# Reworked opening of the first value projection: split first loads across two DMA queues, a dedicated first weight granule, shorter warm-up, and a new column layout for the transposed input

A Trainium2 kernel in Tile, reviewed for correctness before it was run.

## The reference

~~~python
import math
import jax, jax.numpy as jnp
from jax import lax
import numpy as np
D_MODEL = 1024
BATCH = 1
SEQ = 512
DEPTH = 2
D_BRANCH = 512
D_MIX = 3 * D_BRANCH
A_HEADS = 4
A_QK_DIM = 64
A_V_DIM = 2 * A_QK_DIM
A_QK_COLS = A_HEADS * 2 * A_QK_DIM
A_V_COLS = A_HEADS * A_V_DIM
B_HEADS = 4
B_QK_DIM = 64
B_V_DIM = 128
B_QK_COLS = B_HEADS * B_QK_DIM
B_V_COLS = B_HEADS * B_V_DIM
RET_CHUNK = 128
ROPE_BASE = 10000.0
C_GROUPS = 4
C_GROUP_DIM = D_BRANCH // C_GROUPS
POOL_WINDOWS = (2, 4, 8, 16)
NUM_BUCKETS = 32
MAX_DISTANCE = 128
Q_BLOCK = 128
EPS = 1e-6
COLUMN_SIZES = (A_QK_COLS, A_QK_COLS, A_V_COLS, D_BRANCH,
                B_QK_COLS, B_QK_COLS, B_V_COLS, D_BRANCH,
                D_BRANCH, D_BRANCH)
D_IN = 2 * A_QK_COLS + A_V_COLS + 2 * B_QK_COLS + B_V_COLS + 4 * D_BRANCH
kernel_name = "hybrid_diffattn_retention_pool_encoder"
def rmsnorm(x, w):
    xf = x.astype(jnp.float32)
    y = xf * lax.rsqrt(jnp.mean(xf * xf, axis=-1, keepdims=True) + EPS)
    return (y * w.astype(jnp.float32)).astype(x.dtype)
def t5_bucket(rel):
    half = NUM_BUCKETS // 2
    max_exact = half // 2
    ret = jnp.where(rel > 0, half, 0)
    n = jnp.abs(rel)
    nf = jnp.maximum(n, 1).astype(jnp.float32)
    large = max_exact + (jnp.log(nf / max_exact) / math.log(MAX_DISTANCE / max_exact)
                         * (half - max_exact)).astype(jnp.int32)
    large = jnp.minimum(large, half - 1)
    return ret + jnp.where(n < max_exact, n, large)
def diff_attention(q, k, v, rel_bias, lam, lam_init, subln_w):
    B_, S_ = q.shape[0], q.shape[1]
    nb = S_ // Q_BLOCK
    scale = A_QK_DIM ** -0.5
    k_pos = jnp.arange(S_, dtype=jnp.int32)
    qb = q.reshape(B_, nb, Q_BLOCK, A_HEADS, 2, A_QK_DIM).transpose(1, 0, 2, 3, 4, 5)
    bias_table = rel_bias.astype(jnp.float32)
    def block(args):
        q_blk, i = args
        q_pos = i * Q_BLOCK + jnp.arange(Q_BLOCK, dtype=jnp.int32)
        bias = bias_table[t5_bucket(k_pos[None, :] - q_pos[:, None])]
        bias = bias.transpose(2, 0, 1)[None, :, None]
        logits = jnp.einsum('bqhmd,bkhmd->bhmqk', q_blk, k).astype(jnp.float32) * scale + bias
        p = jax.nn.softmax(logits, axis=-1)
        attn = p[:, :, 0] - lam * p[:, :, 1]
        return jnp.einsum('bhqk,bkhd->bqhd', attn.astype(v.dtype), v)
    o = lax.map(block, (qb, jnp.arange(nb, dtype=jnp.int32)))
    o = o.transpose(1, 0, 2, 3, 4).reshape(B_, S_, A_HEADS, A_V_DIM)
    o = rmsnorm(o, subln_w) * (1.0 - lam_init)
    return o.reshape(B_, S_, A_V_COLS)
def rotary(t):
    S_, d = t.shape[1], t.shape[-1]
    half = d // 2
    theta = 1.0 / (ROPE_BASE ** jnp.linspace(0.0, 1.0, half, dtype=jnp.float32))
    ang = jnp.arange(S_, dtype=jnp.float32)[:, None] * theta[None, :]
    cos = jnp.cos(ang)[None, :, None, :]
    sin = jnp.sin(ang)[None, :, None, :]
    t1, t2 = t[..., :half], t[..., half:]
    return jnp.concatenate([t1 * cos - t2 * sin, t1 * sin + t2 * cos], axis=-1)
def retention_dir(q, k, v, log_gamma, strict):
    B_, H, S_, dk = q.shape
    dv = v.shape[-1]
    C = RET_CHUNK
    nc = S_ // C
    idx = jnp.arange(C, dtype=jnp.float32)
    diff = idx[:, None] - idx[None, :]
    mask = (diff > 0) if strict else (diff >= 0)
    decay_intra = jnp.where(mask[None], jnp.exp(log_gamma[:, None, None] * jnp.maximum(diff, 0.0)[None]), 0.0)
    q_dec = jnp.exp(log_gamma[:, None] * (idx + 1.0)[None])[:, :, None]
    k_dec = jnp.exp(log_gamma[:, None] * (C - 1.0 - idx)[None])[:, :, None]
    chunk_dec = jnp.exp(log_gamma * C)[:, None, None]
    qc = q.reshape(B_, H, nc, C, dk).transpose(2, 0, 1, 3, 4)
    kc = k.reshape(B_, H, nc, C, dk).transpose(2, 0, 1, 3, 4)
    vc = v.reshape(B_, H, nc, C, dv).transpose(2, 0, 1, 3, 4)
    def step(R, inp):
        qi, ki, vi = inp
        inner = jnp.einsum('bhnd,bhmd->bhnm', qi, ki) * decay_intra
        out = (jnp.einsum('bhnm,bhmv->bhnv', inner, vi)
               + jnp.einsum('bhnd,bhdv->bhnv', qi * q_dec, R))
        R = R * chunk_dec + jnp.einsum('bhmd,bhmv->bhdv', ki * k_dec, vi)
        return R, out
    R0 = jnp.zeros((B_, H, dk, dv), jnp.float32)
    _, o = lax.scan(step, R0, (qc, kc, vc))
    return o.transpose(1, 2, 0, 3, 4).reshape(B_, H, S_, dv)
def retention(q, k, v, decay_logit):
    B_, S_ = q.shape[0], q.shape[1]
    qf = rotary(q.astype(jnp.float32))
    kf = rotary(k.astype(jnp.float32)) * (B_QK_DIM ** -0.5)
    qf = qf.transpose(0, 2, 1, 3)
    kf = kf.transpose(0, 2, 1, 3)
    vf = v.astype(jnp.float32).transpose(0, 2, 1, 3)
    log_gamma = jax.nn.log_sigmoid(decay_logit.astype(jnp.float32))
    fwd = retention_dir(qf, kf, vf, log_gamma[0], False)
    bwd = retention_dir(jnp.flip(qf, 2), jnp.flip(kf, 2), jnp.flip(vf, 2), log_gamma[1], True)
    o = fwd + jnp.flip(bwd, 2)
    o = o * lax.rsqrt(jnp.mean(o * o, axis=-1, keepdims=True) + EPS)
    return o.transpose(0, 2, 1, 3).reshape(B_, S_, B_V_COLS).astype(v.dtype)
def multiscale_pool(u, pool_w, pool_scale):
    B_, S_ = u.shape[0], u.shape[1]
    uf = u.astype(jnp.float32)
    cs = jnp.concatenate([jnp.zeros_like(uf[:, :1]), jnp.cumsum(uf, axis=1)], axis=1)
    pos = jnp.arange(S_, dtype=jnp.int32)
    outs = []
    for g, w in enumerate(POOL_WINDOWS):
        lo_c, hi_c = g * C_GROUP_DIM, (g + 1) * C_GROUP_DIM
        lo = jnp.clip(pos - w // 2, 0, S_)
        hi = jnp.clip(pos + (w - w // 2), 0, S_)
        window_sum = cs[:, hi, lo_c:hi_c] - cs[:, lo, lo_c:hi_c]
        count = (hi - lo).astype(jnp.float32)[None, :, None]
        outs.append(window_sum / count - uf[:, :, lo_c:hi_c])
    pooled = jnp.stack(outs, axis=2)
    y = jnp.einsum('bsgc,gcd->bsgd', pooled, pool_w.astype(jnp.float32)).reshape(B_, S_, D_BRANCH)
    return (y * pool_scale.astype(jnp.float32)).astype(u.dtype)
def hybrid_layer(x, layer_idx, norm_w, w_in, diff_lambda, diff_subln_w, ret_decay_logit,
                 pool_w, pool_scale, w_out, rel_bias):
    B_, S_ = x.shape[0], x.shape[1]
    h = rmsnorm(x, norm_w)
    proj = jnp.einsum('bsd,de->bse', h, w_in)
    splits = [int(s) for s in np.cumsum(COLUMN_SIZES)[:-1]]
    aq, ak, av, ag, bq, bk, bv, bg, cu, cg = jnp.split(proj, splits, axis=-1)
    lam_init = 0.8 - 0.6 * math.exp(-0.3 * layer_idx)
    lf = diff_lambda.astype(jnp.float32)
    lam = jnp.exp(jnp.sum(lf[0] * lf[1])) - jnp.exp(jnp.sum(lf[2] * lf[3])) + lam_init
    o_a = diff_attention(aq.reshape(B_, S_, A_HEADS, 2, A_QK_DIM),
                         ak.reshape(B_, S_, A_HEADS, 2, A_QK_DIM),
                         av.reshape(B_, S_, A_HEADS, A_V_DIM),
                         rel_bias, lam, lam_init, diff_subln_w)
    o_a = o_a * jax.nn.silu(ag)
    o_b = retention(bq.reshape(B_, S_, B_HEADS, B_QK_DIM),
                    bk.reshape(B_, S_, B_HEADS, B_QK_DIM),
                    bv.reshape(B_, S_, B_HEADS, B_V_DIM),
                    ret_decay_logit)
    o_b = o_b * jax.nn.silu(bg)
    o_c = multiscale_pool(cu, pool_w, pool_scale) * jax.nn.silu(cg)
    mixed = jnp.concatenate([o_a, o_b, o_c], axis=-1)
    return x + jnp.einsum('bse,ed->bsd', mixed, w_out)
def setup_inputs(seed: int = 0) -> dict:
    key = jax.random.key(seed)
    ks = jax.random.split(key, 11)
    x = jax.random.normal(ks[0], (BATCH, SEQ, D_MODEL), jnp.float32)
    norm_w = 1.0 + 0.05 * jax.random.normal(ks[1], (DEPTH, D_MODEL), jnp.float32)
    w_in = jax.random.normal(ks[2], (DEPTH, D_MODEL, D_IN), jnp.float32) * D_MODEL ** -0.5
    diff_lambda = 0.1 * jax.random.normal(ks[3], (DEPTH, 4, A_QK_DIM), jnp.float32)
    diff_subln_w = 1.0 + 0.05 * jax.random.normal(ks[4], (DEPTH, A_V_DIM), jnp.float32)
    e = jnp.stack([5.0 + jnp.arange(B_HEADS, dtype=jnp.float32),
                   5.5 + jnp.arange(B_HEADS, dtype=jnp.float32)])
    ret_decay_logit = (jnp.log(jnp.power(2.0, e) - 1.0)[None]
                       + 0.05 * jax.random.normal(ks[5], (DEPTH, 2, B_HEADS), jnp.float32))
    pool_w = jax.random.normal(ks[6], (DEPTH, C_GROUPS, C_GROUP_DIM, C_GROUP_DIM), jnp.float32) * C_GROUP_DIM ** -0.5
    pool_scale = 0.5 + 0.1 * jax.random.normal(ks[7], (DEPTH, D_BRANCH), jnp.float32)
    w_out = jax.random.normal(ks[8], (DEPTH, D_MIX, D_MODEL), jnp.float32) * D_MIX ** -0.5
    rel_bias = 0.1 * jax.random.normal(ks[9], (NUM_BUCKETS, A_HEADS), jnp.float32)
    final_norm_w = 1.0 + 0.05 * jax.random.normal(ks[10], (D_MODEL,), jnp.float32)
    return {'x': x, 'norm_w': norm_w, 'w_in': w_in, 'diff_lambda': diff_lambda,
            'diff_subln_w': diff_subln_w, 'ret_decay_logit': ret_decay_logit,
            'pool_w': pool_w, 'pool_scale': pool_scale, 'w_out': w_out,
            'rel_bias': rel_bias, 'final_norm_w': final_norm_w}
def reference(x, norm_w, w_in, diff_lambda, diff_subln_w, ret_decay_logit,
              pool_w, pool_scale, w_out, rel_bias, final_norm_w):
    h = x
    for l in range(DEPTH):
        h = hybrid_layer(h, l, norm_w[l], w_in[l], diff_lambda[l], diff_subln_w[l],
                         ret_decay_logit[l], pool_w[l], pool_scale[l], w_out[l], rel_bias)
    return rmsnorm(h, final_norm_w)
_drawn_inputs = setup_inputs
def setup_inputs(seed=0):
    import zlib
    import numpy as np
    out = dict(_drawn_inputs(seed))
    spreads = {}
    factors = {'diff_lambda': 4.214, 'diff_subln_w': 3.336}
    for name, (base, spread) in spreads.items():
        noise = np.random.default_rng([zlib.crc32(name.encode()), seed]).standard_normal(out[name].shape)
        drawn = base * np.exp(spread * noise) if base else spread * noise
        out[name] = __import__('jax').numpy.asarray(drawn.astype(out[name].dtype))
    for name, factor in factors.items():
        out[name] = (out[name] * factor).astype(out[name].dtype)
    return out
~~~

## The kernel before

This version passed the check below.

Parts that the change does not touch are left out, as marked.

~~~python
import math
from contextlib import ExitStack
import numpy as np
import concourse.bass as bass
import concourse.tile as tile
from concourse import mybir
from concourse._compat import with_exitstack
F32 = mybir.dt.float32
F32R = mybir.dt.float32r
AF = mybir.ActivationFunctionType
ALU = mybir.AluOpType
AX = mybir.AxisListType
P = 128
S = 512
D = 1024
KD = D // P
NT = S // P
DEPTH = 2
EPS = 1e-6
WINDOWS = (2, 4, 8, 16)
AQ, AK, AV, AG, BQ, BK, BV, BG, CU, CG = 0, 512, 1024, 1536, 2048, 2304, 2560, 3072, 3584, 4096
WBUFS = 5
PADL = 8
START = "k0 k1 k2 k3 k4 k5 x0 k6 x2 k7 I x3 x1 R V"
UW = PADL + S + 8
HALF = (slice(0, 512), slice(512, 1024))
ORDERS = [
    "bv t1 cu2 cg2 t0 cu0 bg0 bqk0 bg1 B0 B1 bg2 bqk1 Cy2 cu1 qk1 bg3 B3 cg0 t2 cg3 cg1 B2 cu3 Cy3 Cy0 ag1 ag0 av qk0 A1 Cy1 A0 oRT0 ag3 qk3 ag2 Am0 qk2 oT1 A3 Am1 Am3 oRS1 A2 oS0 oU1 Am2 oU0 oPQ0 oPQ1",
    "bv cu1 bg0 bqk0 cg0 cu3 bg1 cu0 Cy0 cg3 B0 bqk1 B1 qk1 cu2 qk0 bg3 B3 Cy3 cg2 cg1 bg2 B2 Cy2 ag0 Cy1 ag1 oT0 qk2 av A1 oS0 ag2 qk3 A2 oT1 Am2 A0 ag3 oU0 A3 Am0 oR0 Am3 Am1 oU1 oPQ0 oPQRS1",
]
ORDERS = [o.split() for o in ORDERS]
def weight_granules():
    out = []
    for l in range(DEPTH):
        for u in ORDERS[l]:
            if u in ("bv", "av"):
                out += [("w_in", l, (256 * g, BV if u == "bv" else AV), (2, 512)) for g in range(4)]
                continue
            kind, i = u[:-1], int(u[-1])
            if kind in ("bg", "ag", "cu", "cg"):
                out.append(("w_in", l, (0, {"bg": BG, "ag": AG, "cu": CU, "cg": CG}[kind] + i * P), (8, P)))
            elif kind in ("bqk", "qk"):
                out += [("w_in", l, (0, c + i * P), (8, P)) for c in ((BQ, BK) if kind == "bqk" else (AQ, AK))]
            elif kind[0] == "o":
                out += [("w_out", l, ("PQRSTU".index(c) * 256, 512 * i), (2, 512)) for c in kind[1:]]
    return out
PAIRS = {"P": ("A", 0), "Q": ("A", 2), "R": ("B", 0), "S": ("B", 2), "T": ("C", 0), "U": ("C", 2)}
HIGH = {"A": 3620, "Am": 380, "B": 3200, "t": -30, "av": 200, "qk": 60, "o": 110, "bqk": 80, "Cy": 2480, "cu": 0, "bg": 40, "cg": 20, "ag": -80}
def _axes(text):
    out, group = [], None
    for w in text.replace("(", " ( ").replace(")", " ) ").split():
        if w == "(":
            group = []
        elif w == ")":
            out.append(group)
            group = None
        elif group is not None:
            group.append(w)
        else:
            out.append([w])
    return out
class View:
    def __init__(self, base, p0, p1, idx, steps):
        self.base, self.p0, self.p1, self.idx, self.steps = base, p0, p1, idx, steps
    def __getitem__(self, key):
        key = key if isinstance(key, tuple) else (key,)
        a, b, _ = key[0].indices(self.p1 - self.p0)
        return View(self.base, self.p0 + a, self.p0 + b, self.idx[key[1:]], self.steps + (("get", key),))
    def bitcast(self, dt):
        return View(self.base, self.p0, self.p1, self.idx, self.steps + (("bitcast", dt),))
    def rearrange(self, pattern, **sizes):
        if self.base.space == "dram":
            return View(self.base, self.p0, self.p1, self.idx, self.steps + (("rearrange", pattern, sizes),))
        lhs, rhs = (_axes(t) for t in pattern.split("->"))
        dims = {}
        for group, n in zip(lhs[1:], self.idx.shape):
            known = 1
            for g in group:
                known *= sizes.get(g, 1)
            for g in group:
                dims[g] = sizes.get(g, n // known)
        flat = [g for group in lhs[1:] for g in group]
        want = [g for group in rhs[1:] for g in group]
# ... lines 84 to 90 left out
    def spread(self, n):
        return View(self.base, self.p0, self.p1, np.repeat(self.idx[..., None], n, -1), self.steps + (("spread", n),))
    def mask(self):
        if self.base.space == "dram":
            return 1
        m = np.zeros(self.base.free, np.uint8)
        m[self.idx.reshape(-1)] = 1
        return int.from_bytes(np.packbits(m).tobytes(), "big")
    def resolve(self):
        t = self.base.real
        for step in self.steps:
            if step[0] == "get":
                t = t[step[1]]
            elif step[0] == "bitcast":
# ... lines 105 to 114 left out
class Base:
    def __init__(self, space, tag, shape, bufs, dt):
        self.space, self.tag, self.shape, self.bufs, self.dt = space, tag, list(shape), bufs, dt
        self.free = math.prod(shape[1:])
# ... lines 119 to 123 left out
LATENCY = {("PE", "PE"): 0, ("DVE", "DVE"): 127, ("ACT", "ACT"): 0, ("POOL", "POOL"): 60, ("SP", "SP"): 0,
# ... lines 125 to 127 left out
class Recorder:
    def __init__(self):
        self.ops, self.boost, self.unit = [], 0, ""
        for name, engine in (("tensor", "PE"), ("vector", "DVE"), ("scalar", "ACT"), ("gpsimd", "POOL"), ("sync", "SP")):
            setattr(self, name, _Engine(self, name, engine))
    def tile(self, space, tag, shape, bufs, dt):
        b = Base(space, tag, shape, bufs, dt)
        return View(b, 0, shape[0], np.arange(b.free).reshape(shape[1:]), ())
    def add(self, name, engine, method, args, kw):
        op = Op()
        op.engine, op.method, op.args, op.kw = engine, (name, method), args, kw
# ... lines 139 to 172 left out
    def schedule(self):
# ... lines 174 to 179 left out
        for op in self.ops:
            op.nb = len(op.bases)
            for b in op.bases:
                if id(b) not in tile_ops:
                    tile_ops[id(b)] = []
                    fifo.setdefault(b.tag, []).append((b, tile_ops[id(b)]))
                    slots.setdefault(b.tag, [(0, i, {}) for i in range(b.bufs)])
                tile_ops[id(b)].append(op)
        heads = {t: 0 for t in fifo}
        free = {e: 584 for e in ("PE", "DVE", "ACT", "POOL", "SP")}
        pools = {e: [] for e in free}
        bus, queue, order = 0, [], []
        def enable(op):
            if op.need == 0 and op.nb == 0:
                pools[op.engine].append(op)
        def grant(tag):
            q = fifo[tag]
            while heads[tag] < len(q) and slots[tag]:
                b, ops = q[heads[tag]]
                slots[tag].sort(key=lambda s: s[:2])
                _, b.slot, last = slots[tag].pop(0)
                heads[tag] += 1
                for op in ops:
                    for e, t in last.items():
                        op.ready = max(op.ready, t + latency(e, op.engine))
                    op.nb -= 1
                    enable(op)
        for tag in fifo:
            grant(tag)
        def ready(op):
            t = op.ready
            for b in op.banks:
                for e, end in b.last.items():
                    if e != op.engine:
                        t = max(t, end + latency(e, op.engine))
            return t
        for op in self.ops:
            op.banks = [b for b in op.bases if b.space == "psum"]
        while len(order) < len(self.ops):
            best = None
            for e, pl in pools.items():
                if pl:
                    t = max(free[e], min(ready(op) for op in pl))
                    if best is None or t < best[0]:
                        best = (t, e)
            assert best is not None, "the order of the units leaves every engine waiting"
            t, e = best
            pl = pools[e]
            op = min((o for o in pl if ready(o) <= t + SLACK[e]), key=lambda o: o.prio)
            pl.remove(op)
            start = max(t, ready(op))
            op.start = start
            free[e] = start + op.hold
            if e == "SP":
                bus = max(bus, start + 1100) + op.time
                op.end = bus + 908
                queue.append(op.end)
                if len(queue) >= QUEUE:
                    free[e] = max(free[e], queue[-QUEUE])
            else:
                op.end = start + op.time
            order.append(op)
            for b in op.bases:
                b.left -= 1
                b.last[e] = max(b.last.get(e, 0), op.end)
                if b.left == 0:
                    slots[b.tag].append((max(b.last.values()), b.slot, b.last))
                    grant(b.tag)
            for u in op.users:
                u.need -= 1
                u.ready = max(u.ready, op.end + latency(e, u.engine))
                enable(u)
        self.span = max(op.end for op in order)
        return order
class _Engine:
    def __init__(self, rec, name, engine):
        self._rec, self._name, self._engine = rec, name, engine
    def __getattr__(self, method):
        return lambda *args, **kw: self._rec.add(self._name, self._engine, method, args, kw)
WARM = 16
QUEUE = 8
FINE = 2
SLACK = {"PE": 0, "DVE": 80, "ACT": 40, "POOL": 0, "SP": 0}
def cost(engine, method, args, kw):
    out = args[0]
    n = out.idx.size if isinstance(out, View) else 0
    psum = any(isinstance(a, View) and a.base.space == "psum" for a in args)
    if engine == "PE":
        if method == "transpose":
            return 109, 109
        f32 = args[1].base.dt == F32 and not any(s[0] == "bitcast" for s in args[1].steps)
        if f32:
            return 2 * 110 + 4 * n * 0.417, 2 * 110 + 4 * n * 0.417
        t = max(107, n * 0.417) + 2.5
        return t, t
    if engine == "POOL" and method == "dma_start":
        return (3000 if out.base.space == "dram" else 5500), 600
    if engine == "SP":
        nbytes = (out.p1 - out.p0) * n * 4 if isinstance(out, View) and out.base.space != "dram" else P * D * 4
        if isinstance(out, View) and out.base.space == "dram":
            nbytes = 16384
        return nbytes / 360.0, 475
    if engine == "DVE":
        if method == "tensor_tensor":
            t = 1.041 * n + 69
        elif method == "scalar_tensor_tensor":
            t = 1.041 * n + (130 if isinstance(args[2], View) else 69)
        elif method == "tensor_scalar":
            t = (1.17 if psum else 0.64) * n + 69
        elif method == "tensor_copy":
            t = (1.04 if psum else 0.521) * n + 68
        elif method == "reciprocal":
            t = 6.2 * n + 69
        elif method == "memset":
            t = 9
        else:
            t = 1.041 * max(n, 2) + 75
        return t, t
    if engine == "ACT":
        t = 0.833 * n + (52 if psum else 94)
        for k in ("bias", "scale"):
            t += 93 * isinstance(kw.get(k), View)
        t += 93 * ("accum_out" in kw)
        return t, t
    if method == "tensor_tensor" and kw["op"] == ALU.pow:
        return 300 + 164 * n, 300 + 164 * n
    if method == "tensor_tensor":
        return 60 + 2.2 * n, 60 + 2.2 * n
    return 60 + 1.3 * n, 60 + 1.3 * n
def record(ins: dict, out: bass.AP):
    nc = Recorder()
    x_d = ins["x"][0]
    def sb(tag, shape, bufs=1, dt=F32, name=None):
        return nc.tile("sb", tag, shape, bufs, dt)
    def bank(tag, bufs):
        return nc.tile("psum", tag, [P, S], bufs, F32)
    def pj():
        return bank("pj", 3)
    def lgp():
        return bank("lg", 2)
    def tpp():
        return bank("tp", 2)
    def ovp():
        return bank("ov", 1)
    def soft():
        return sb("soft", [P, S], 4)
    def ttile(shape=(P, 1024), dt=F32):
        return sb("T", shape, 4, dt)
    def mixed(tag):
        return sb(tag, [P, 2, S], 4, F32R)
    xt = [[sb(f"x{t}{half}", [P, 512]) for half in range(2)] for t in range(NT)]
    def load_bcast(row):
        t = ttile()
        nc.sync.dma_start(t, row.partition_broadcast(P))
        return t
    def load_x(t):
        for half in range(2):
            nc.sync.dma_start(xt[t][half], x_d[t * P:(t + 1) * P, HALF[half]])
    neghalf = sb("neghalf", [P, 4])
    nc.vector.memset(neghalf, -0.5)
    nc.scalar.copy(sb("st", [P, 4], 4), neghalf)
    ident = sb("ident", [P, P])
    ones = sb("u", [P, UW], 1, F32R)[:, 0:P]
    onesf = sb("T", [P, 1024], 4)[:, 0:P]
    nc.vector.memset(onesf, 1.0)
    nc.vector.tensor_copy(ones, onesf)
    granules = [(i, shape) for i, (_, _, _, shape) in enumerate(weight_granules())]
    wt = []
    wstate = [0]
    def emit_granule(parts=1):
        at, (nk, nc_) = granules[len(wt)]
        shp = [P, nk, nc_]
        src = ins["wg"][at].rearrange("p (k c) -> p k c", k=nk)
        raw = sb("wraw", shp, 2)
        hi = sb("wh", shp, WBUFS, F32R)
        lo = sb("wl", shp, WBUFS, F32R)
        n = shp[1] // parts
        for i in range(parts):
            k = slice(i * n, (i + 1) * n)
            was, nc.boost = nc.boost, HIGH.get("w", 0)
            nc.sync.dma_start(raw[:, k, :], src[:, k, :])
            split(hi[:, k, :], lo[:, k, :], raw[:, k, :])
            nc.boost = was
        wt.append((hi, lo))
    def take(n):
        i = wstate[0]
        wstate[0] += n
        while len(wt) < min(i + WBUFS, len(granules)):
            emit_granule()
        return wt[i:i + n]
    def split(dh, dl, src):
        nc.scalar.copy(dh, src)
        nc.vector.tensor_tensor(dl, src, dh.bitcast(F32), op=ALU.subtract)
    stats = {}
    def square(t, half, junk, part=None):
        if half == 0:
            stats[t] = sb("st", [P, 4], 4)
        st = stats[t]
        c = slice(0, 512) if part is None else part
        at = half if c.stop == 512 else 3
        nc.scalar.activation(junk, xt[t][half][:, c], AF.Square, scale=1.0 / math.sqrt(D), accum_out=st[:, at:at + 1])
        if half == 0:
            nc.vector.tensor_scalar(st[:, 0:1], st[:, 0:1], EPS, None, op0=ALU.add)
        elif c.stop < 512:
            nc.vector.tensor_tensor(st[:, 0:1], st[:, 0:1], st[:, 3:4], op=ALU.add)
        else:
            nc.vector.tensor_scalar(st[:, 1:2], st[:, 1:2], st[:, 0:1], None, op0=ALU.add)
            nc.gpsimd.tensor_tensor(st[:, 2:3], st[:, 1:2], neghalf[:, 0:1], op=ALU.pow)
    def scaled(t, wb, dst, half):
        c = HALF[half]
        nc.vector.scalar_tensor_tensor(dst[:, c], xt[t][half], stats[t][:, 2:3], wb[:, c], op0=ALU.mult, op1=ALU.mult)
    def transpose4(src):
        tp = tpp()
        for j in range(4):
            nc.tensor.transpose(tp[:, j * P:(j + 1) * P], src[:, j * P:(j + 1) * P], ident)
        return tp.rearrange("p (j c) -> p j c", j=4)
    def norm_tile(t, wb, hh, hl):
        xs = ttile()
        if t not in stats:
# ... lines 399 to 402 left out
        for b in range(2):
            tv = transpose4(xs[:, HALF[b]])
            split(hh[:, b * 4:b * 4 + 4, t * P:(t + 1) * P], hl[:, b * 4:b * 4 + 4, t * P:(t + 1) * P], tv)
    def mm3(ps, lh, ll, rh, rl, first, last):
        nc.tensor.matmul(ps, lh, rh, start=first, stop=False)
        nc.tensor.matmul(ps, lh, rl, start=False, stop=False)
        nc.tensor.matmul(ps, ll, rh, start=False, stop=last)
    def mm_stacked(ps, qk, m, cols):
        nc.tensor.matmul(ps, qk[:, m, cols], qk[:, 2 + 2 * m, :], start=True, stop=False)
        nc.tensor.matmul(ps, qk[:, m, cols], qk[:, 3 + 2 * m, :], start=False, stop=True)
    def proj_tok(ps, gs, hh, hl, t):
        for k in range(KD):
            wh, wl = gs[k // 2]
            mm3(ps, hh[:, k, t * P:(t + 1) * P], hl[:, k, t * P:(t + 1) * P],
                wh[:, k % 2, :], wl[:, k % 2, :], k == 0, k == KD - 1)
    def proj_T(hh, hl):
        (wh, wl), = take(1)
        ps = pj()
        for k in range(KD):
            mm3(ps, wh[:, k, :], wl[:, k, :], hh[:, k, :], hl[:, k, :], k == 0, k == KD - 1)
        return ps
    def stack_halves(dst, slots, src, scale, dup):
        for m in range(2):
            a, b = slice(64 * m, 64 * m + 64), slice(64 - 64 * m, P - 64 * m)
            s0 = slots + (2 * m if dup else m)
            hi = dst[a, s0, :]
            lo = dst[a, s0 + 1, :] if dup else dst[b, s0, :]
            if scale == 1.0:
                split(hi, lo, src[a, :])
            else:
                nc.scalar.activation(hi, src[a, :], AF.Copy, scale=scale)
                nc.vector.scalar_tensor_tensor(lo, src[a, :], scale, hi.bitcast(F32), op0=ALU.mult, op1=ALU.subtract)
            if dup:
                nc.scalar.copy(dst[b, s0:s0 + 2, :], dst[a, s0:s0 + 2, :].bitcast(F32))
    def headnorm(ov, scale, g, og, spread=None):
        o = sb("hn", [P, UW], 1)[:, 0:S]
        nc.scalar.copy(o.rearrange("p (j c) -> p j c", j=4), ov.rearrange("p (c j) -> p j c", j=4))
        nc.vector.scalar_tensor_tensor(og, ov, scale, g, op0=ALU.mult, op1=ALU.mult)
        tv = transpose4(o)
        st = sb("st4", [P, 8], 2)
# ... lines 443 to 446 left out
        row = nc.tile("dram", "row", [S], 4, F32)
# ... lines 448 to 471 left out
    gdram = nc.tile("dram", "gd", [4, 1024], 1, F32)
    ddram = nc.tile("dram", "dd", [8, 1024], 1, F32)
    edge = sb("edge", [P, 32])
    kdec = sb("kdec", [P, 32])
    def decay_tables():
# ... lines 477 to 501 left out
        dist = ttile()
        nc.sync.dma_start(dist[0:8, :], ins["c_dist"].partition_broadcast(8))
        arg = ttile()
        nc.vector.tensor_scalar(arg[0:8, :], dist[0:8, :], lg[:, 0:1], None, op0=ALU.mult)
        nc.vector.scalar_tensor_tensor(arg[0:8, :], dist[0:8, :], nb, arg[0:8, :], op0=ALU.mult, op1=ALU.min)
        nc.scalar.activation(arg[0:8, :], arg[0:8, :], AF.Exp)
        nc.sync.dma_start(ddram, arg[0:8, :])
        krow = soft()
        for i, first in enumerate((256, 384, 511, 639)):
            nc.sync.dma_start(krow[8 * i:8 * i + 8, 0:P], ddram[:, first:first + P])
        kt = tpp()
        nc.tensor.transpose(kt[:, 0:32], krow[0:32, 0:P], ident[0:32, 0:32])
        nc.vector.tensor_copy(kdec, kt[:, 0:32])
    def column_tables():
        nc.sync.dma_start(cols[:, 0:10], ins["scales"])
        for l in range(DEPTH):
            lam_init = 0.8 - 0.6 * math.exp(-0.3 * l)
            nc.vector.tensor_scalar(cols[:, l:l + 1], cols[:, l:l + 1], 0.5 * (1.0 - lam_init), None, op0=ALU.mult)
        nc.vector.tensor_scalar(cols[:, 2:10], cols[:, 2:10], 0.5, None, op0=ALU.mult)
        nc.sync.dma_start(edge[:, 0:26], ins["c_edge"].partition_broadcast(P))
    def bias_tables():
        oh, ohr = ttile(), ttile(dt=F32R)
        rb = soft()[0:32, 0:4]
        rbs = sb("rbs", [64, 4], 1, F32R)
        nc.sync.dma_start(rb, ins["rel_bias"])
        nc.sync.dma_start(oh[0:64, :], ins["c_onehot"])
        nc.scalar.copy(ohr[0:64, :], oh[0:64, :])
        split(rbs[0:32, :], rbs[32:64, :], rb)
        gsb = ttile()
        for i in range(2):
            ps = lgp()
            nc.tensor.matmul(ps[0:4, :], rbs, ohr[0:64, HALF[i]], start=True, stop=True)
            nc.vector.tensor_scalar(gsb[0:4, HALF[i]], ps[0:4, :], -1.0, None, op0=ALU.mult)
        nc.sync.dma_start(gdram, gsb[0:4, :])
        dl = soft()
        nc.sync.dma_start(dl, ins["diff_lambda"].rearrange("l a d -> (l a d)").partition_broadcast(P))
        dv = dl.rearrange("p (l a b d) -> p l a b d", l=2, a=2, b=2)
        pr = soft()[:, 0:256].rearrange("p (l a d) -> p l a d", l=2, a=2)
        nc.vector.tensor_tensor(pr, dv[:, :, :, 0, :], dv[:, :, :, 1, :], op=ALU.mult)
        ls = cols[:, 12:16]
        nc.vector.tensor_reduce(ls, pr.rearrange("p l a d -> p (l a) d"), axis=AX.X, op=ALU.add)
        nc.scalar.activation(ls, ls, AF.Exp)
        for l in range(DEPTH):
            lam_init = 0.8 - 0.6 * math.exp(-0.3 * l)
            nc.vector.tensor_tensor(lam_t[l], ls[:, 2 * l:2 * l + 1], ls[:, 2 * l + 1:2 * l + 2], op=ALU.subtract)
            nc.vector.tensor_scalar(lam_t[l], lam_t[l], lam_init, None, op0=ALU.add)
    def toeplitz(src, row):
        t = sb("wide", [P, 896], 1)
        nc.sync.dma_start(t, src.window(row, 0, [[1, P], [1, 896]]))
        return t
    def chunk_decay(row):
        t = sb("wide", [P, 896], 1)[:, 0:512].rearrange("p (j c) -> p j c", j=2)
        nc.sync.dma_start(t, ddram.window(row, 256, [[1, P], [P, 2], [1, 256]]))
        return t
    def toep_tile(t, i):
        return t[:, i * P:i * P + S][:, ::-1]
    class Layer:
        def __init__(self, l):
            self.l = l
            self.hh, self.hl = sb("hh", [P, KD, S], 1, F32R), sb("hl", [P, KD, S], 1, F32R)
            self.gates, self.qk, self.og = {}, {}, {}
            self.rb = self.rc = self.tables = None
            self.mix = {"A": {}, "B": {}, "C": {}}
        def norm(self, t, wb):
            norm_tile(t, wb, self.hh, self.hl)
        def values(self):
            self.vh, self.vl = sb("vh", [P, NT, 512], 1, F32R), sb("vl", [P, NT, 512], 1, F32R)
            gs = take(4)
            for t in range(NT):
                ps = pj()
                proj_tok(ps, gs, self.hh, self.hl, t)
                self.store_values(t, ps)
        def first_values(self):
            self.vh, self.vl = sb("vh", [P, NT, 512], 1, F32R), sb("vl", [P, NT, 512], 1, F32R)
            self.rb, self.rc = sb("rb", [P, S]), edge[:, 28:32]
            dummy = sb("soft", [P, S], 4, mybir.dt.bfloat16)
            nc.vector.memset(dummy, 0.0)
            warm = tpp()
            for _ in range(WARM):
                nc.tensor.matmul(warm[:, 0:256], dummy[:, 0:P], dummy[:, 0:256], start=True, stop=True)
            banks = [lgp(), lgp(), ovp(), pj()]
            for u in START.split():
                i = int(u[1:] or 0)
                if u[0] == "k":
                    xw = ttile()
                    nc.sync.dma_start(xw[:, 0:S + 4], ins["xT_w"][i * P:(i + 1) * P, :])
                    raw, w = xw[:, 0:S], xw[:, S:S + 1]
                    nc.scalar.activation(self.hh[:, i, :], raw, AF.Copy, scale=w)
                    nc.vector.scalar_tensor_tensor(self.hl[:, i, :], raw, w, self.hh[:, i, :].bitcast(F32), op0=ALU.mult, op1=ALU.subtract)
                    if i % 2 == 0:
                        emit_granule(2 if i < FINE else 1)
                    wh, wl = wt[i // 2]
                    for t in range(NT):
                        ts = slice(t * P, (t + 1) * P)
                        mm3(banks[t], self.hh[:, i, ts], self.hl[:, i, ts], wh[:, i % 2, :], wl[:, i % 2, :], i == 0, i == KD - 1)
                elif u[0] == "x":
                    load_x(i)
                    for half in range(2):
                        square(i, half, soft())
                    nc.vector.tensor_copy(self.rc[:, i:i + 1], stats[i][:, 2:3])
                elif u[0] == "I":
                    nc.sync.dma_start(ident, ins["c_ident"])
                elif u[0] == "R":
                    dg, dh, dl = soft(), sb("soft", [P, S], 4, F32R), sb("soft", [P, S], 4, F32R)
                    for t in range(NT):
                        nc.vector.tensor_scalar(dg[:, t * P:(t + 1) * P], ident, self.rc[:, t:t + 1], None, op0=ALU.mult)
                    split(dh, dl, dg)
                    ps = tpp()
                    nc.tensor.matmul(ps, ones, dh, start=True, stop=False)
                    nc.tensor.matmul(ps, ones, dl, start=False, stop=True)
                    nc.scalar.copy(self.rb, ps)
                else:
                    for t in range(NT):
                        self.store_values(t, banks[t])
            wstate[0] = 4
        def store_values(self, t, ps):
            hi, lo = self.vh[:, t, :], self.vl[:, t, :]
            if self.rc is None:
                split(hi, lo, ps)
            else:
                r = self.rc[:, t:t + 1]
                nc.scalar.activation(hi, ps, AF.Copy, scale=r)
                nc.vector.scalar_tensor_tensor(lo, ps, r, hi.bitcast(F32), op0=ALU.mult, op1=ALU.subtract)
        def scaled_T(self, ps, scale=1.0):
            if self.rb is None:
                return ps, scale
            t = soft()
            nc.vector.scalar_tensor_tensor(t, ps, scale, self.rb, op0=ALU.mult, op1=ALU.mult)
            return t, 1.0
        def to_mixed(self, branch, h, og):
            m = mixed("mB" if branch == "B" else "mAC")
            split(m[:, 0, :], m[:, 1, :], og)
            self.mix[branch][h] = m
        def gate(self, key):
            ps, _ = self.scaled_T(proj_T(self.hh, self.hl))
            g = sb("gate", [P, S], 2)
            nc.scalar.activation(g, ps, AF.Tanh, scale=0.5)
            nc.vector.scalar_tensor_tensor(g, g, 1.0, ps, op0=ALU.add, op1=ALU.mult)
            self.gates[key] = g
        def rotated(self):
            ps = proj_T(self.hh, self.hl)
            if self.tables is None:
                self.tables = [sb("cos", [P, S]), sb("sin", [P, S])]
                for t, name in zip(self.tables, ("c_cos", "c_sin")):
                    nc.sync.dma_start(t, ins[name])
                    if self.rb is not None:
                        nc.vector.tensor_tensor(t, t, self.rb, op=ALU.mult)
            cosT, sinT = self.tables
            sw = soft()
            for q in range(4):
                a, b = 32 * q, 32 * (q ^ 1)
                nc.scalar.copy(sw[a:a + 32, :], ps[b:b + 32, :])
            r = soft()
            nc.vector.tensor_tensor(r, ps, cosT, op=ALU.mult)
            nc.vector.tensor_tensor(sw, sw, sinT, op=ALU.mult)
            nc.vector.tensor_tensor(r, r, sw, op=ALU.add)
            return r
        def b_qk(self, pr):
            t = sb("qk", [P, 6, S], 2, F32R)
            row = 4 * self.l + 2 * pr
            r = self.rotated()
            stack_halves(t, 0, r, 1.0, False)
            qd = sb("qd", [P, S], 1)
            for hd in range(2):
                nc.sync.dma_start(qd[64 * hd:64 * hd + 64, :].rearrange("p (j c) -> p j c", j=2),
                                  ddram.window(row + hd, 255, [[0, 64], [257, 2], [1, 256]]))
            qr = soft()
            nc.vector.tensor_tensor(qr, r, qd[:, ::-1], op=ALU.mult)
            qx = sb("qx", [P, 2, S], 1, F32R)
            stack_halves(qx, 0, qr, 1.0, False)
            r = self.rotated()
            stack_halves(t, 2, r, 1.0, True)
            tv = transpose4(r)
            kr = soft()
            nc.vector.tensor_tensor(kr.rearrange("p (i g d) -> p i g d", i=4, g=2), tv.rearrange("p i (g d) -> p i g d", g=2),
                                    kdec.rearrange("p (i g) -> p i g", i=4)[:, :, row:row + 2].spread(64), op=ALU.mult)
# ... lines 678 to 820 left out
    for l in range(DEPTH):
        nxt = None
        stats.clear()
        ORDER = ORDERS[l]
        half0 = max(n for n, u in enumerate(ORDER) if u[0] == "o" and u[-1] == "0")
        for n, u in enumerate(ORDER):
            before_end = None
            if u == ORDER[-1]:
# ... lines 829 to 833 left out
                else:
                    fw = load_bcast(ins["final_norm_w"])
                    xw = {}
                    def weigh(t, half, engine, c):
                        if (t, half) not in xw:
                            xw[t, half] = soft()
# ... lines 840 to 846 left out
                    def after(t):
# ... lines 848 to 853 left out
                        for half in range(2):
# ... lines 855 to 857 left out
                            else:
                                if (t, half) not in xw:
                                    weigh(t, half, nc.gpsimd, slice(0, 512))
                                elif half == 1:
                                    weigh(t, half, nc.vector, slice(256, 512))
                                if (t, half) == (NT - 1, 1):
                                    nc.scalar.activation(y[:, c], xw[t, half], AF.Copy, scale=stats[t][:, 2:3])
                                else:
                                    nc.vector.tensor_scalar(y[:, c], xw[t, half], stats[t][:, 2:3], None, op0=ALU.mult)
                            nc.sync.dma_start(out[0, t * P:(t + 1) * P, c], y[:, c])
                        nc.boost = 0
            elif n == half0:
                def after(t):
                    square(t, 0, soft())
            else:
                after = None
            nc.boost, nc.unit = HIGH.get(u if u == "av" else "o" if u[0] == "o" else u[:-1], 0), u
            if l > 0 or n > 0:
                lay.run(u, after, before_end)
            nc.boost = 0
        lay = nxt
    return nc
@with_exitstack
def trunk(ctx: ExitStack, tc: tile.TileContext, ins: dict, out: bass.AP):
    pools = {
        "sb": ctx.enter_context(tc.tile_pool(name="sb", bufs=1)),
        "psum": ctx.enter_context(tc.tile_pool(name="ps", bufs=1, space=bass.MemoryType.PSUM)),
        "dram": ctx.enter_context(tc.tile_pool(name="dr", bufs=1, space=bass.MemoryType.DRAM)),
    }
    with tc.manual_schedule():
        for op in record(ins, out).schedule():
            for b in op.bases:
                if b.real is None:
                    name = f"{b.tag}_{b.slot}"
                    b.real = pools[b.space].tile(b.shape, b.dt, tag=name, bufs=1, name=name)
            def real(v):
                return v.resolve() if isinstance(v, View) else v
            name, method = op.method
            op.inst = getattr(getattr(tc.nc, name), method)(*[real(a) for a in op.args], **{k: real(v) for k, v in op.kw.items()})
def _constants():
    lin = np.linspace(0.0, 1.0, 32, dtype=np.float32)
    theta = np.float32(1.0) / (10000.0 ** lin.astype(np.float64)).astype(np.float32)
    ang = (theta[:, None] * np.arange(S, dtype=np.float32)[None, :]).astype(np.float64)
    cos = np.cos(ang).astype(np.float32)
    sin = np.sin(ang).astype(np.float32)
    rel = 511 - np.arange(1024)
    dist = rel.astype(np.float32)
    onehot = np.zeros((32, 1024), np.float32)
    for j, r in enumerate(rel):
        n = abs(int(r))
        b = n
        if n >= 8:
            b = 8
            while b < 15 and n * n >= 64 * 2 ** (b - 7):
                b += 1
        onehot[b + (16 if r > 0 else 0), j] = 1.0
    edge = np.ones(26, np.float32)
    for gi, w in enumerate(WINDOWS):
        hw = w // 2
        o = 2 * hw - 2 - gi
        for p in range(hw):
            edge[o + p] = w / (p + hw)
        for i, p in enumerate(range(S - hw + 1, S)):
            edge[o + hw + i] = w / (S - (p - hw))
    return {
        "c_ident": np.eye(P, dtype=np.float32),
        "c_cos": np.tile(cos, (4, 1)),
        "c_sin": np.tile(np.concatenate([-sin, sin]), (2, 1)),
        "c_dist": dist,
        "c_onehot": np.tile(onehot, (2, 1)),
        "c_edge": edge,
    }
def _arrays(inputs):
    plain = ("x", "norm_w", "diff_lambda", "pool_w", "rel_bias", "final_norm_w")
    a = {n: np.ascontiguousarray(inputs[n]) for n in plain}
    a["xT_w"] = np.concatenate([a["x"][0].T] + 4 * [a["norm_w"][0][:, None]], axis=1)
    a["scales"] = np.concatenate([np.asarray(inputs["diff_subln_w"]).T, np.asarray(inputs["pool_scale"]).reshape(8, P).T], axis=1)
    a["decay"] = np.ascontiguousarray(np.asarray(inputs["ret_decay_logit"]).transpose(0, 2, 1).reshape(8, 2))
    wg = np.empty((len(weight_granules()), P, 1024), np.float32)
    for g, (name, l, (r, c), (nk, n)) in zip(wg, weight_granules()):
        g[:] = np.asarray(inputs[name])[l, r:r + nk * P, c:c + n].reshape(nk, P, n).transpose(1, 0, 2).reshape(P, 1024)
    a["wg"] = wg
    a.update(_constants())
    return a
def kernel(**inputs):
    import concourse.bacc as bacc
    from concourse.bass_utils import run_bass_kernel_spmd
    nc = bacc.Bacc("TRN2", target_bir_lowering=False, num_devices=1, dynamic_dma_scratch_size=1024)
    arrays, aps = {}, {}
    for name, a in _arrays(inputs).items():
        arrays[f"in_{name}"] = a
        aps[name] = nc.dram_tensor(f"in_{name}", a.shape, mybir.dt.from_np(a.dtype), kind="ExternalInput").ap()
    o = nc.dram_tensor("out_0", (1, S, D), F32, kind="ExternalOutput").ap()
    with tile.TileContext(nc) as tc:
        trunk(tc, aps, o)
    r = run_bass_kernel_spmd(nc, [arrays], core_ids=[0])
    return r.results[0]["out_0"]
~~~

## The change

The change aims to start the first real matmul sooner. It cuts the first activation block and the first weight granule into smaller pieces, and issues some of them from the ScalarE queue so that they run beside the SyncE loads. The first token tile's opening product is issued as two 256-column matmuls, so it can begin once half of the weight row has landed. The norm weight moves to the front of `xT_w` so that one short load brings both the scale and the first 128 columns, and the warm-up is trimmed to 12 matmuls on an operand cleared earlier.

~~~diff
--- before.py
+++ after.py
@@ -23,8 +23,9 @@
 PADL = 8
 START = "k0 k1 k2 k3 k4 k5 x0 k6 x2 k7 I x3 x1 R V"
 UW = PADL + S + 8
 HALF = (slice(0, 512), slice(512, 1024))
+HALF0 = (slice(0, 256), slice(256, 512))
 ORDERS = [
     "bv t1 cu2 cg2 t0 cu0 bg0 bqk0 bg1 B0 B1 bg2 bqk1 Cy2 cu1 qk1 bg3 B3 cg0 t2 cg3 cg1 B2 cu3 Cy3 Cy0 ag1 ag0 av qk0 A1 Cy1 A0 oRT0 ag3 qk3 ag2 Am0 qk2 oT1 A3 Am1 Am3 oRS1 A2 oS0 oU1 Am2 oU0 oPQ0 oPQ1",
     "bv cu1 bg0 bqk0 cg0 cu3 bg1 cu0 Cy0 cg3 B0 bqk1 B1 qk1 cu2 qk0 bg3 B3 Cy3 cg2 cg1 bg2 B2 Cy2 ag0 Cy1 ag1 oT0 qk2 av A1 oS0 ag2 qk3 A2 oT1 Am2 A0 ag3 oU0 A3 Am0 oR0 Am3 Am1 oU1 oPQ0 oPQRS1",
 ]
@@ -255,11 +256,10 @@
     def __init__(self, rec, name, engine):
         self._rec, self._name, self._engine = rec, name, engine
     def __getattr__(self, method):
         return lambda *args, **kw: self._rec.add(self._name, self._engine, method, args, kw)
-WARM = 16
+WARM = 12
 QUEUE = 8
-FINE = 2
 SLACK = {"PE": 0, "DVE": 80, "ACT": 40, "POOL": 0, "SP": 0}
 def cost(engine, method, args, kw):
     out = args[0]
     n = out.idx.size if isinstance(out, View) else 0
@@ -271,8 +271,10 @@
         if f32:
             return 2 * 110 + 4 * n * 0.417, 2 * 110 + 4 * n * 0.417
         t = max(107, n * 0.417) + 2.5
         return t, t
+    if engine == "ACT" and method == "dma_start":
+        return 2600, 60
     if engine == "POOL" and method == "dma_start":
         return (3000 if out.base.space == "dram" else 5500), 600
     if engine == "SP":
         nbytes = (out.p1 - out.p0) * n * 4 if isinstance(out, View) and out.base.space != "dram" else P * D * 4
@@ -334,8 +336,10 @@
         return t
     def load_x(t):
         for half in range(2):
             nc.sync.dma_start(xt[t][half], x_d[t * P:(t + 1) * P, HALF[half]])
+    dummy = sb("soft", [P, S], 4, mybir.dt.bfloat16)
+    nc.vector.memset(dummy[:, 0:256], 0.0)
     neghalf = sb("neghalf", [P, 4])
     nc.vector.memset(neghalf, -0.5)
     nc.scalar.copy(sb("st", [P, 4], 4), neghalf)
     ident = sb("ident", [P, P])
@@ -345,22 +349,31 @@
     nc.vector.tensor_copy(ones, onesf)
     granules = [(i, shape) for i, (_, _, _, shape) in enumerate(weight_granules())]
     wt = []
     wstate = [0]
-    def emit_granule(parts=1):
+    def emit_granule():
         at, (nk, nc_) = granules[len(wt)]
         shp = [P, nk, nc_]
         src = ins["wg"][at].rearrange("p (k c) -> p k c", k=nk)
         raw = sb("wraw", shp, 2)
         hi = sb("wh", shp, WBUFS, F32R)
         lo = sb("wl", shp, WBUFS, F32R)
-        n = shp[1] // parts
-        for i in range(parts):
-            k = slice(i * n, (i + 1) * n)
-            was, nc.boost = nc.boost, HIGH.get("w", 0)
-            nc.sync.dma_start(raw[:, k, :], src[:, k, :])
-            split(hi[:, k, :], lo[:, k, :], raw[:, k, :])
-            nc.boost = was
+        was, nc.boost = nc.boost, HIGH.get("w", 0)
+        nc.sync.dma_start(raw, src)
+        split(hi, lo, raw)
+        nc.boost = was
+        wt.append((hi, lo))
+    def first_granule():
+        at, (nk, n) = granules[0]
+        shp = [P, nk, n]
+        src = ins["wg"][at].rearrange("p (k c) -> p k c", k=nk)
+        raw, hi, lo = sb("wraw", shp, 2), sb("wh", shp, WBUFS, F32R), sb("wl", shp, WBUFS, F32R)
+        for c, engine in zip(HALF0, (nc.scalar, nc.sync)):
+            engine.dma_start(raw[:, 0, c], src[:, 0, c])
+            nc.vector.tensor_copy(hi[:, 0, c], raw[:, 0, c])
+        nc.vector.tensor_tensor(lo[:, 0, :], raw[:, 0, :], hi[:, 0, :].bitcast(F32), op=ALU.subtract)
+        nc.sync.dma_start(raw[:, 1, :], src[:, 1, :])
+        split(hi[:, 1, :], lo[:, 1, :], raw[:, 1, :])
         wt.append((hi, lo))
     def take(n):
         i = wstate[0]
         wstate[0] += n
@@ -573,27 +586,37 @@
                 self.store_values(t, ps)
         def first_values(self):
             self.vh, self.vl = sb("vh", [P, NT, 512], 1, F32R), sb("vl", [P, NT, 512], 1, F32R)
             self.rb, self.rc = sb("rb", [P, S]), edge[:, 28:32]
-            dummy = sb("soft", [P, S], 4, mybir.dt.bfloat16)
-            nc.vector.memset(dummy, 0.0)
             warm = tpp()
             for _ in range(WARM):
                 nc.tensor.matmul(warm[:, 0:256], dummy[:, 0:P], dummy[:, 0:256], start=True, stop=True)
             banks = [lgp(), lgp(), ovp(), pj()]
             for u in START.split():
                 i = int(u[1:] or 0)
                 if u[0] == "k":
                     xw = ttile()
-                    nc.sync.dma_start(xw[:, 0:S + 4], ins["xT_w"][i * P:(i + 1) * P, :])
-                    raw, w = xw[:, 0:S], xw[:, S:S + 1]
-                    nc.scalar.activation(self.hh[:, i, :], raw, AF.Copy, scale=w)
+                    src = ins["xT_w"][i * P:(i + 1) * P, :]
+                    raw, w = xw[:, 4:S + 4], xw[:, 0:1]
+                    parts = (slice(0, P), slice(P, S)) if i == 0 else (slice(0, S),)
+                    for c in parts:
+                        lead = slice(0 if c.start == 0 else c.start + 4, c.stop + 4)
+                        (nc.sync if c.start == 0 else nc.scalar).dma_start(xw[:, lead], src[:, lead])
+                        nc.scalar.activation(self.hh[:, i, c], raw[:, c], AF.Copy, scale=w)
+                        if i == 0 and c.start == 0:
+                            first_granule()
                     nc.vector.scalar_tensor_tensor(self.hl[:, i, :], raw, w, self.hh[:, i, :].bitcast(F32), op0=ALU.mult, op1=ALU.subtract)
-                    if i % 2 == 0:
-                        emit_granule(2 if i < FINE else 1)
+                    if i % 2 == 0 and i > 0:
+                        emit_granule()
                     wh, wl = wt[i // 2]
                     for t in range(NT):
                         ts = slice(t * P, (t + 1) * P)
+                        if i == 0 and t == 0:
+                            for c in HALF0:
+                                nc.tensor.matmul(banks[t][:, c], self.hh[:, i, ts], wh[:, 0, c], start=c.start == 0, stop=False)
+                            nc.tensor.matmul(banks[t], self.hh[:, i, ts], wl[:, 0, :], start=False, stop=False)
+                            nc.tensor.matmul(banks[t], self.hl[:, i, ts], wh[:, 0, :], start=False, stop=False)
+                            continue
                         mm3(banks[t], self.hh[:, i, ts], self.hl[:, i, ts], wh[:, i % 2, :], wl[:, i % 2, :], i == 0, i == KD - 1)
                 elif u[0] == "x":
                     load_x(i)
                     for half in range(2):
@@ -929,9 +952,9 @@
     }
 def _arrays(inputs):
     plain = ("x", "norm_w", "diff_lambda", "pool_w", "rel_bias", "final_norm_w")
     a = {n: np.ascontiguousarray(inputs[n]) for n in plain}
-    a["xT_w"] = np.concatenate([a["x"][0].T] + 4 * [a["norm_w"][0][:, None]], axis=1)
+    a["xT_w"] = np.concatenate(4 * [a["norm_w"][0][:, None]] + [a["x"][0].T], axis=1)
     a["scales"] = np.concatenate([np.asarray(inputs["diff_subln_w"]).T, np.asarray(inputs["pool_scale"]).reshape(8, P).T], axis=1)
     a["decay"] = np.ascontiguousarray(np.asarray(inputs["ret_decay_logit"]).transpose(0, 2, 1).reshape(8, 2))
     wg = np.empty((len(weight_granules()), P, 1024), np.float32)
     for g, (name, l, (r, c), (nk, n)) in zip(wg, weight_granules()):
~~~

## The check

The check is the build for the chip, then a run in the instruction-level simulator with its race detector on. The run must end, and the outputs must be finite and agree with the reference within bounds. The ways it can end:

A. it passes
B. a data race: two accesses to the same memory (SBUF, PSUM or DRAM) that nothing orders, a PSUM bank conflict among them
C. a semaphore race: a wait that different increments can meet, or an increment or clear that is not ordered with a wait and can change what the wait sees
D. deadlock or hang: instructions wait on each other for ever, whether the build finds the cycle, the simulator stops, or the run times out
E. NaN or inf turns up in an output or on the way
F. wrong values: finite, but they differ from the reference by more than the check allows
G. a read of memory that was never written or still holds another tile's data, or an access out of bounds
H. the build refuses the kernel: no space, an operand or instruction that the hardware rules do not allow, or a check of the builder such as low-precision accumulation
I. the chip stops the program with an error

## The review, before the run

**PSUM accumulation in `banks[0]` (least trusted).** The opening product is now `for c in HALF0: nc.tensor.matmul(banks[t][:, c], ..., start=c.start == 0, stop=False)`.
- The first matmul has `start=True` on columns 0:256. The Trainium skill's PSUM page says this clears the written bits of the whole 2 KiB bank in the quadrants written, here all 512 columns on 128 partitions.
- The second matmul, `start=False` on 256:512, therefore finds clear bits and overwrites. A second `start=True` would have been the mistake.
- The `wl` and `hl` products then add over the full bank, and every later `k` adds with `i == 0` false.

**Order of the two halves.** Their column masks are disjoint, so the recorder may see no dependency between them. If the right half ran first, the left half's `start` would clear its bits and the `wl` product would overwrite its partial sum. The modelled times are:
- The left half's load is on ACT. At 584 it is the first ready ACT operation, since the `st` copy still waits on a memset. It ends at 584 + 2600 = 3184.
- The right half's load is second on SP, after the 132-column `xw` load. It issues at 1059, the bus finishes at 1059 + 1100 + 364 = 2523, and it ends at 3431.
- The DVE copies then run left before right. DVE's slack of 80 with `key=lambda o: o.prio` also favours the left one when the two are close.
- On PE the left matmul is ready first.

PE then executes in the emitted order. The margin is about 250 ns before cross-engine latencies that are not shown, so by the cost model the left comes first even without an explicit edge.

**Input layout.** `xT_w` is now four weight columns followed by 512 columns of x.
- `raw = xw[:, 4:S + 4]` and `w = xw[:, 0:1]` match it.
- For `k0` the leads are 0:132 and 132:516, which tile 0:516 with no gap. For the other blocks the lead is 0:516.
- `hl` reads all of `raw` and so follows both loads. No unwritten column is read.

**First granule.** Granule 0 is `bv`, shape (2, 512).
- Row 0 is loaded as 0:256 and 256:512, and row 1 is loaded whole.
- `hi` row 0 is written by two DVE copies into F32R, as `ones` already is. `lo` is the residual after both copies. Row 1 uses `split`.
- `wt` receives one entry at `k0` and one each at `k2`, `k4`, `k6`, so `wt[i // 2]` and `wstate[0] = 4` agree.

**Warm-up operand.** `dummy[:, 0:256]` is cleared, and the matmuls read only 0:128 and 0:256. It takes a `soft` slot earlier and frees it after 12 matmuls that depend only on the memset and a `tp` bank. No slot cycle arises.

**DMA on ACT.** ScalarE may issue plain HWDGE loads. Both targets are first uses of their slots with no prior reader. The activation on `hh[:, 0, 128:512]` reads `xw` after the ACT load, and Tile places the semaphore wait for that. The two queues write disjoint bytes. The cost branch returns a (time, hold) pair ahead of the generic ACT formula.

**Names and closures.** `FINE` and the `parts` argument lose their only visible uses together. `dummy` and `first_granule` are locals of `record` and visible to the `Layer` methods.

**Numerics.** It is the same three-term split with the same operands. Copying on DVE instead of ACT still leaves `lo` as the residual of the `hi` actually stored.

**Hardware rules.** The F32R matmul at 256 columns stays inside one bank and starts at an aligned offset. No tile grew, so space is unchanged.

Chances: A 87%, B 2%, C 1%, D 1%, E 1%, F 4%, G 1%, H 2%, I 1%.

Forecast: A

## The result

The version passed the check. It also gave the right result on a Trainium2 chip.

## Which parts matter

Each of these was run through the same check:

- the change without its part at lines 596 to 933 (from `mm3(banks[t], self.hh[:, i, ts], self.hl[:, i, ts], wh[:, i % 2, :], w`) of the kernel before: gave wrong values ("output 0 (1, 512, 1024): relative error 1.106e+00 (under 2e-2 is asked for); farthest at (0, 337, 375): 3.358642339706421 for -1.9740087985992432")

## Why

The riskiest place is the split opening product in `banks[0]`: `nc.tensor.matmul(banks[t][:, c], self.hh[:, i, ts], wh[:, 0, c], start=c.start == 0, stop=False)`. The Trainium skill's page on PSUM says that a starting matmul clears the written bits of its whole 2 KiB bank in the quadrants it writes. It also says that a matmul without the flag overwrites where a bit is clear and adds where it is set.

The left half starts and clears all 512 columns. The right half finds clear bits and overwrites. The `wl` and `hl` products then add over both halves, and every later block adds because `i == 0` is false.

Two slips would break this; neither was run:
- With `start=True` on both halves, the second would clear the left half's bits, and the `wl` product would replace the left partial sum.
- With the right half emitted first, the left half's start would clear the right half's bits, and the right partial sum would be lost.

By the recorder's cost model the left half comes first. The left load is modelled to end at 3184 and the right one at 3431. The `hh` part is modelled to be ready at about 3073 before latencies, so the weight copies decide, and the left matmul becomes ready first. Whether the recorder also draws an explicit edge between the halves cannot be told from the printed lines. The passing run and the right chip result show that this build's values came out right.

The second place is the input layout. The host now writes `np.concatenate(4 * [a["norm_w"][0][:, None]] + [a["x"][0].T], axis=1)`, and the kernel reads `raw, w = xw[:, 4:S + 4], xw[:, 0:1]`. The run with a part left out bears on this. That part covers two things: the inserted split product before `mm3`, and the `xT_w` line. Without it the result was wrong values, "relative error 1.106e+00".

The code points to the layout as the cause. With the old array, column 0 is token 0 of x, so it would be used as the norm weight. Columns 4:516 would be x shifted by four tokens, with four weight columns at the end. Everything read would be written and finite, but wrong. Restoring plain `mm3` for the first token tile should be harmless, since it starts the bank once over all columns. No run separates the two edits, so this attribution rests on reading.

The partial loads of the first block tile the row exactly. `lead = slice(0 if c.start == 0 else c.start + 4, c.stop + 4)` gives 0:132 and 132:516. The first activation reads columns 4:132 and the weight column, all inside the first load. Ending that load at 128 would have left four columns unwritten when read (not run).

The ScalarE and SyncE loads write disjoint bytes of `xw` and `raw`, and each reader depends on the loads it covers. `hl` reads all of `raw` and so follows both `xw` loads. `lo[:, 0, :]` reads the whole first row and so follows both `hi` copies.

The warm-up is safe because `nc.vector.memset(dummy[:, 0:256], 0.0)` covers exactly what the matmuls read, `dummy[:, 0:P]` and `dummy[:, 0:256]`. Whether the change saves any time is not shown.

## On a chip

The chip run is given and gave the right result, so this build's values on trn2 were right for the tested input. The speed that the split loads and the shorter warm-up aim for is open, because the modelled load times come from the kernel's own `cost` function and nothing shown measures them. If another build's schedule swapped the two half matmuls, the skill's PSUM page says the chip would give wrong numbers without raising an error.

## The review in hindsight

The forecast was right. The deciding step was working the start flag through the bank: "A second `start=True` would have been the mistake." It then noticed that the two halves touch disjoint columns and put numbers on their order, instead of assuming program order. Those numbers agree with the printed cost model.

The layout check was also right: "`raw = xw[:, 4:S + 4]` and `w = xw[:, 0:1]` match it." The run with a part left out gave wrong values. By reading, a mismatch between the host array and these slices accounts for that, so this short line carried more weight than its place in the list suggests. The review named the split product as least trusted, and no run shown tests that product on its own. Whether the order rests on the cost model or on an edge stays unconfirmed, since the recorder's dependency code is among the lines left out.

## What to carry to other kernels

When one output bank is opened by several partial matmuls on different columns of the same partitions, and later matmuls still add onto all of them, let only the first one issued carry the start flag, and check what fixes their order, because the clear covers the whole bank in the quadrants written and not just the columns written. Quadrants that the first one does not write are not cleared by it. When a host array's column order changes, compare it with every slice that reads it. The run with the old packing restored, along with one other edit, ended in finite wrong values, not in an unwritten read.
